# A change to a kernel

A Trainium2 kernel in Tile. Each change is traced through the code before it is run; then its result is given, and at the end why.

## The inputs

From the reference program:

~~~python
D_MODEL = 1024
BATCH = 1
SEQ = 512
DEPTH = 1
HEAD_DIM = 64
MOBA_HEADS = 8
MOBA_BLOCK = 256
MOBA_TOPK = 3
DSA_HEADS = 8
DSA_MAX_TOPK = 256
IDX_HEADS = 8
IDX_DIM = 64
N_GROUPS = 4
EXPERTS_PER_GROUP = 8
N_EXPERTS = N_GROUPS * EXPERTS_PER_GROUP
EXPERT_TOPK = 2
EXPERT_FF = 512
DISPATCH_BLOCK = 256
Q_CHUNK = 128
ROPE_THETA = 10000.0
RMS_EPS = 1e-6
NEG = -1e30
MOBA_WIDTH = MOBA_HEADS * HEAD_DIM
DSA_WIDTH = DSA_HEADS * HEAD_DIM
IDX_SCALE = (IDX_HEADS * IDX_DIM) ** -0.5
IN_SIZES = (MOBA_WIDTH,) * 3 + (DSA_WIDTH,) * 3 + (IDX_HEADS * IDX_DIM, IDX_DIM, IDX_HEADS, D_MODEL, D_MODEL)
IN_COLS = sum(IN_SIZES)
SPLIT_POINTS = tuple(int(v) for v in np.cumsum(IN_SIZES)[:-1])
kernel_name = "hybrid_moba_dsa_hier_moe_block"
_drawn_inputs = setup_inputs
def setup_inputs(seed: int = 0) -> dict:
    key = jax.random.key(seed)
    ks = jax.random.split(key, 16)
    nrm = jax.random.normal
    f32 = jnp.float32
    return {
        "x": nrm(ks[0], (BATCH, SEQ, D_MODEL), f32),
        "g_mix": 1.0 + 0.02 * nrm(ks[1], (DEPTH, D_MODEL), f32),
        "w_in": nrm(ks[2], (DEPTH, D_MODEL, IN_COLS), f32) * D_MODEL ** -0.5,
        "w_proj_a": nrm(ks[3], (DEPTH, MOBA_WIDTH, D_MODEL), f32) * MOBA_WIDTH ** -0.5,
        "w_proj_b": nrm(ks[4], (DEPTH, DSA_WIDTH, D_MODEL), f32) * DSA_WIDTH ** -0.5,
        "w_out": nrm(ks[5], (DEPTH, D_MODEL, D_MODEL), f32) * D_MODEL ** -0.5,
        "g_ffn": 1.0 + 0.02 * nrm(ks[6], (DEPTH, D_MODEL), f32),
        "w_group": nrm(ks[7], (DEPTH, D_MODEL, N_GROUPS), f32) * D_MODEL ** -0.5,
        "b_group": 0.01 * nrm(ks[8], (DEPTH, N_GROUPS), f32),
        "w_expert": nrm(ks[9], (DEPTH, D_MODEL, N_EXPERTS), f32) * D_MODEL ** -0.5,
        "b_expert": 0.01 * nrm(ks[10], (DEPTH, N_EXPERTS), f32),
        "w1": nrm(ks[11], (DEPTH, N_EXPERTS, D_MODEL, EXPERT_FF), f32) * D_MODEL ** -0.5,
        "w3": nrm(ks[12], (DEPTH, N_EXPERTS, D_MODEL, EXPERT_FF), f32) * D_MODEL ** -0.5,
        "w2": nrm(ks[13], (DEPTH, N_EXPERTS, EXPERT_FF, D_MODEL), f32) * EXPERT_FF ** -0.5,
        "g_final": 1.0 + 0.02 * nrm(ks[14], (D_MODEL,), f32),
    }
def setup_inputs(seed=0):
    import zlib
    import numpy as np
    out = dict(_drawn_inputs(seed))
    spreads = {}
    factors = {'g_mix': 2.706, 'b_group': 15.181, 'b_expert': 14.289, 'g_final': 8.255, 'g_ffn': 4.466}
    for name, (base, spread) in spreads.items():
        noise = np.random.default_rng([zlib.crc32(name.encode()), seed]).standard_normal(out[name].shape)
        drawn = base * np.exp(spread * noise) if base else spread * noise
        out[name] = __import__('jax').numpy.asarray(drawn.astype(out[name].dtype))
    for name, factor in factors.items():
        out[name] = (out[name] * factor).astype(out[name].dtype)
    return out
~~~

## The kernel

This version passes the check below. Parts that the changes do not touch are left out, as marked.

~~~python
import math
from contextlib import ExitStack
import numpy as np
import concourse.bass as bass
import concourse.tile as tile
from concourse import mybir
from concourse._compat import with_exitstack
F32 = mybir.dt.float32
F32R = mybir.dt.float32r
BF16 = mybir.dt.bfloat16
I32 = mybir.dt.int32
AF = mybir.ActivationFunctionType
ALU = mybir.AluOpType
AX = mybir.AxisListType
PSUM = bass.MemoryType.PSUM
P = 128
T = 512
D = 1024
NT = T // P
NK = D // P
DH = 64
NH = 8
TOPK = 128
NE = 32
NG = 4
EPG = 8
FF = 512
CAP = 64
CW = 256
EPS = 1e-6
NEG = -1e30
DROP = -3e38
BIGPOS = 1048576.0
IDX_SCALE = (8 * 64) ** -0.5
C_COLS = {}
def _const_block():
    parts = []
    def put(name, a):
        first = sum(p.shape[1] for p in parts)
        C_COLS[name] = (first, a.shape[1])
        parts.append(a.astype(np.float32))
# ... lines 42 to 49 left out
def _rope_block():
    inv = np.power(np.float32(10000.0), -np.arange(0, DH, 2, dtype=np.float32) / np.float32(DH))
    ang = np.arange(T, dtype=np.float32)[None, :] * inv.astype(np.float32)[:, None]
    cs = np.tile(np.cos(ang), (4, 1))
    sn = np.tile(np.sin(ang), (4, 1))
    mask = np.zeros((P, T), np.float32)
    mask[:, T - P:] = np.where(np.arange(P)[None, :] <= np.arange(P)[:, None], 0.0, NEG)
    return np.stack([cs, sn, mask], 1).astype(np.float32)
CONST = _const_block()
ROPE = _rope_block()
CHUNKS = ["qi0", "qi1", "va0", "va1", "qa0", "ka0", "qa1", "ka1", "vb0", "vb1", "qb0", "kb0", "qb1", "kb1",
          "ga0", "ga1", "ga2", "ga3", "gb0", "gb1", "gb2", "gb3"]
BASE = {"qa": 0, "ka": 512, "va": 1024, "qb": 1536, "kb": 2048, "vb": 2560, "qi": 3072, "ki": 3584, "wi": 3648,
        "ga": 3656, "gb": 4680}
def _chunk_cols(name):
    base, n = BASE[name[:2]], int(name[2:])
    if name[0] in "qk":
        heads = base + DH * (4 * n + np.arange(4))[:, None] + np.arange(DH // 2)[None, :]
        return np.concatenate([heads.reshape(-1), heads.reshape(-1) + DH // 2])
    return base + CW * n + np.arange(CW)
N_SLOTS = 14
N_MORE = 3
class Slots:
    def __init__(self):
        self.idle, self.held, self.count = [], {}, 0
    def add(self, pool, n, prefix):
        self.idle += [(pool, f"{prefix}{i}") for i in range(n)]
    def get(self, shape, dtype, name):
        assert self.idle, name
        assert math.prod(shape[1:]) <= 2048, (name, shape)
        place = self.idle.pop(0)
        self.count += 1
        t = place[0].tile(shape, dtype, tag=place[1], name=f"{name}_{self.count}")
        self.held[id(t)] = (place, t)
        return t
    def free(self, *tiles):
        for t in tiles:
            self.idle.append(self.held.pop(id(t))[0])
@with_exitstack
def layer_kernel(ctx: ExitStack, tc: tile.TileContext, xT, x, w_ki, w_ch, w_ab, w_out, g_mix, g_ffn, g_ffnk, g_fin, w_r, b_r,
                 w1, w3, w2, const, rope, out):
    nc = tc.nc
    pe, act, dve, pool, sp = nc.tensor, nc.scalar, nc.vector, nc.gpsimd, nc.sync
    cp = ctx.enter_context(tc.tile_pool(name="cp", bufs=1))
    sm = ctx.enter_context(tc.tile_pool(name="sm", bufs=3))
    big = ctx.enter_context(tc.tile_pool(name="big", bufs=1))
    pm = ctx.enter_context(tc.tile_pool(name="pm", bufs=3, space=PSUM))
    pa = ctx.enter_context(tc.tile_pool(name="pa", bufs=2, space=PSUM))
    pt_ = ctx.enter_context(tc.tile_pool(name="pt_", bufs=2, space=PSUM))
    pb = ctx.enter_context(tc.tile_pool(name="pb", bufs=1, space=PSUM))
    S = Slots()
    S.add(big, N_SLOTS, "s")
    temps = {"r": (ctx.enter_context(tc.tile_pool(name="t2r", bufs=1)), 8)}
    ring, mix = ExitStack(), ExitStack()
    rawp = ring.enter_context(tc.tile_pool(name="rawp", bufs=2, side="right"))
    wp = ring.enter_context(tc.tile_pool(name="wp", bufs=2, side="right"))
    c1 = mix.enter_context(tc.tile_pool(name="c1", bufs=1))
    t2p = mix.enter_context(tc.tile_pool(name="t2p", bufs=1))
    temps["e"], temps["p"] = (t2p, 3), (t2p, 4)
    def t2(shape, dtype=F32, name="t2", tag="r"):
        return temps[tag][0].tile(shape, dtype, tag=tag, name=name, bufs=temps[tag][1])
    def small(shape, name, dtype=F32):
        return sm.tile(shape, dtype, tag=name, name=name)
    def bank(name="mm"):
        return pm.tile([P, 512], F32, tag="mm", name=name)
    def split(hi, lo, raw, eng):
        act.copy(hi, raw)
        eng.tensor_tensor(lo, raw, hi.bitcast(F32), ALU.subtract)
    def load_split(src, cols=CW):
        hi, lo = [wp.tile([P, NK, cols], F32R, tag=n, name=n) for n in ("wh", "wl")]
        for a in range(0, NK, 4):
            raw = rawp.tile([P, 4, cols], F32, tag="raw", name="raw")
            sp.dma_start(out=raw, in_=src[:, a:a + 4])
            split(hi[:, a:a + 4], lo[:, a:a + 4], raw, pool if a else dve)
        return hi, lo
    def load_split_half(src):
        both = S.get([P, 2, 4, CW], F32R, "wab")
        raw = rawp.tile([P, 4, CW], F32, tag="raw", name="raw")
        sp.dma_start(out=raw, in_=src)
        split(both[:, 0], both[:, 1], raw, dve)
        return both
    xg = cp.tile([P, NK], F32, name="xg")
    sp.dma_start(out=xg, in_=g_mix)
# ... lines 133 to 138 left out
        sp.dma_start(out=r, in_=xT[:, k])
# ... lines 140 to 143 left out
    cb = cp.tile([P, CONST.shape[1]], F32, name="cb")
    sp.dma_start(out=cb, in_=const)
    def cst(name):
        a, n = C_COLS[name]
        return cb[:, a:a + n]
    ident, ones = cst("ident"), cst("ones")
    rc = c1.tile([P, 4, T], F32, name="rc")
    cosr, sinr, cmask, rbc = rc[:, 0], rc[:, 1], rc[:, 2], rc[:, 3]
    xtok = [S.get([P, 2, D], F32, "xtok") for _ in range(2)]
    ssq = cp.tile([P, NT], F32, name="ssq")
    rstd = cp.tile([P, NT], F32, name="rstd")
    half = cp.tile([P, NT], F32, name="half")
    dve.memset(half, -0.5)
    junk = S.get([P, 2, D], F32, "junk")
    for t in range(NT):
        xt = xtok[t // 2][:, t % 2]
        sp.dma_start(out=xt, in_=x[t * P:(t + 1) * P])
        act.activation(junk[:, t % 2], xt, AF.Square, accum_out=ssq[:, t:t + 1])
    sp.dma_start(out=rc[:, 0:3], in_=rope)
    dve.tensor_scalar(rstd, ssq, 1.0 / D, EPS, ALU.mult, ALU.add)
    pool.tensor_tensor(rstd, rstd, half, ALU.pow)
    def xk(k, part):
        return (xh if part == 0 else xl)[k // 4][:, k % 4]
    def proj_T(w, col, ps, rows=P):
        hi, lo = w
        for k in range(NK):
            a = hi[:, k, col:col + P]
            pe.matmul(ps, a, xk(k, 0), start=k == 0, stop=False)
            pe.matmul(ps, a, xk(k, 1), start=False, stop=False)
            pe.matmul(ps, lo[:, k, col:col + P], xk(k, 0), start=False, stop=k == NK - 1)
    def rope_apply(na, nb, r1, r2, lo_a, lo_b):
        rows = r1.shape[0]
        t = t2([rows, T], name="rt")
        dve.tensor_tensor(r1, na, cosr[lo_a:lo_a + rows], ALU.mult)
        dve.tensor_tensor(t, nb, sinr[lo_b:lo_b + rows], ALU.mult)
        dve.tensor_tensor(r1, r1, t, ALU.subtract)
        u = t2([rows, T], name="ru")
        dve.tensor_tensor(r2, na, sinr[lo_a:lo_a + rows], ALU.mult)
        dve.tensor_tensor(u, nb, cosr[lo_b:lo_b + rows], ALU.mult)
        dve.tensor_tensor(r2, r2, u, ALU.add)
    def split2(r):
        rows = r.shape[0]
        h = t2([rows, T], F32R, "rh")
        l = t2([rows, T], F32R, "rl")
        split(h, l, r, pool)
        return h, l
    def rope_split(pa_, pb_, rows=P, lo_b=0):
        r1, r2 = t2([rows, T], name="r1"), t2([rows, T], name="r2")
        rope_apply(pa_, pb_, r1, r2, 0, lo_b)
        return split2(r1) + split2(r2)
    def two_blocks(w):
        psa, psb = bank(), bank()
        proj_T(w, 0, psa)
        proj_T(w, P, psb)
        return psa, psb
    def q_quad(name, ps=None):
        psa, psb = ps or two_blocks(load_split(w_ch[CHUNKS.index(name)]))
        qs = S.get([P, 4, T], F32R, "q" + name)
        h1, l1, h2, l2 = rope_split(psa, psb)
        for j in range(4):
            src = slice(32 * j, 32 * j + 32)
            h0, l0 = (0, 64) if j % 2 == 0 else (64, 0)
            for a, r in ((h0, h1), (h0 + 32, h2), (l0, l1), (l0 + 32, l2)):
                move(qs[a:a + 32, j], r[src])
        return qs
    def k_quad(name, klo, ofs):
        psa, psb = two_blocks(load_split(w_ch[CHUNKS.index(name)]))
        ks = S.get([P, 4, T], F32R, "k" + name)
        h1, l1, h2, l2 = rope_split(psa, psb)
        for j in range(4):
            src = slice(32 * j, 32 * j + 32)
            for a, r in ((0, h1), (32, h2), (64, h1), (96, h2)):
                move(ks[a:a + 32, j], r[src])
            a = 64 * (j % 2)
            move(klo[a:a + 32, ofs + j // 2], l1[src])
            move(klo[a + 32:a + 64, ofs + j // 2], l2[src])
        return ks
    def v_proj(name):
# ... lines 222 to 233 left out
        return v
    def move(dst, src):
        sp.dma_start(out=dst.bitcast(F32), in_=src.bitcast(F32))
    kst = S.get([P, 4, T], F32R, "kst")
# ... lines 238 to 240 left out
    rps = pb.tile([P, 512], F32, tag="o", name="rps")
# ... lines 242 to 256 left out
    wi = c1.tile([P, NT, NH], F32, name="wi")
    tp = pt_.tile([P, 512], F32, tag="tr", name="tp")
# ... lines 259 to 263 left out
    for i in range(1, NT):
        bias_b[i] = c1.tile([P, (i + 1) * P], F32, name=f"bias{i}")
    def idx_scores(i):
        n = (i + 1) * P
        sc = bias_b[i]
        for h in range(NH):
            qs = qis[h // 4][:, h % 4, i * P:(i + 1) * P]
            a = 64 * (h % 2)
            ps = pa.tile([P, 512], F32, tag="sc", name="ips")
# ... lines 273 to 278 left out
    def topk_steps(i):
        sc = bias_b[i]
        for _ in range(TOPK // 8):
            m8 = small([P, 8], "m8")
            dve.max(m8, sc)
            dve.match_replace(sc, m8, sc, DROP)
            yield
        dve.tensor_scalar(sc, sc, DROP / 2, NEG, ALU.is_gt, ALU.mult)
# ... lines 287 to 289 left out
    def topk_all():
        for i in range(1, NT):
            yield from topk_steps(i)
            yield
    topk = topk_all()
    def side(gen, n):
        for _ in range(n):
            if next(gen, "end") == "end":
                return
    def attend(qs, ks, klo, kofs, v, h0, ops, bias_of, pr):
        for i in range(NT):
# ... lines 301 to 303 left out
            for s in range(2):
                j = 2 * pr + s
                a = 64 * s
                ps = pa.tile([P, 512], F32, tag="sc", name="ps")
# ... lines 308 to 316 left out
                tr = pt_.tile([P, 512], F32, tag="tr", name="tr")
# ... lines 318 to 327 left out
    def causal(i):
        return cmask[:, T - (i + 1) * P:]
    def sparse(i):
        return cmask[:, T - P:] if i == 0 else bias_b[i]
    def attend_quad(quad, v, bias_of, oh, ol):
        qs, ks, klo, kofs, n = quad
        for pr in range(2):
            ops = pb.tile([P, 512], F32, tag="o", name="ops")
            attend(qs, ks, klo, kofs, v, 4 * n, ops, bias_of, pr)
            act.copy(oh[:, 2 * n + pr], ops)
            dve.tensor_tensor(ol[:, 2 * n + pr], ops, oh[:, 2 * n + pr].bitcast(F32), ALU.subtract)
    def quads(name, n, klo):
        return (q_quad(f"q{name}{n}"), k_quad(f"k{name}{n}", klo, 2 * n), klo, 2 * n, n)
# ... lines 341 to 358 left out
    attend_quad(qd2, vb, sparse, *oT["b"])
    def branch(name, half, n):
        wg = load_split(w_ch[CHUNKS.index(f"g{name}{n}")])
        wo = load_split_half(w_ab[half, n])
# ... lines 363 to 383 left out
        for c, g, py in branch("a", 0, n):
# ... lines 385 to 389 left out
        for c, g, py in branch("b", 1, n):
# ... lines 391 to 397 left out
    more = ctx.enter_context(tc.tile_pool(name="more", bufs=1, reuse_waits="tile"))
    S.add(more, N_MORE, "m")
    gff = S.get([P, D], F32, "gff")
    sp.dma_start(out=gff, in_=g_ffn)
    wr = cp.tile([P, NK, NG + NE], F32, name="wr")
    br = cp.tile([P, NG + NE], F32, name="br")
    gfk = cp.tile([P, NK], F32, name="gfk")
    sp.dma_start(out=wr, in_=w_r)
    sp.dma_start(out=br, in_=b_r)
    sp.dma_start(out=gfk, in_=g_ffnk)
    for k in range(NK):
        dve.tensor_scalar(wr[:, k], wr[:, k], gfk[:, k:k + 1], None, ALU.mult)
    x2 = [S.get([P, 2, D], F32, "x2") for _ in range(2)]
    def x2t(t):
        return x2[t // 2][:, t % 2]
    for t in range(NT):
        sp.dma_start(out=x2t(t), in_=x[t * P:(t + 1) * P])
    def x2_chunk(n, w, t):
        hi, lo = w
        ps = bank()[:, :CW]
        sl = slice(t * P, (t + 1) * P)
        for k in range(NK):
            a = mh[k // 4][:, k % 4, sl]
            pe.matmul(ps, a, hi[:, k], start=k == 0, stop=False)
            pe.matmul(ps, a, lo[:, k], start=False, stop=False)
            pe.matmul(ps, ml[k // 4][:, k % 4, sl], hi[:, k], start=False, stop=k == NK - 1)
        o = x2t(t)[:, n * CW:(n + 1) * CW]
        dve.tensor_tensor(o, ps, o, ALU.add)
    def halves():
        for e in range(0, NE, 2):
            for m in range(3):
                for part in range(2):
                    for s in range(2):
                        yield e + s, m, part
    todo = list(halves())
    have = {}
    def fetch(n):
        for _ in range(n):
            if not todo or not S.idle:
                return
            e, m, part = todo.pop(0)
            t = S.get([P, 2048], F32, "we")
            src = (w1, w3, w2)[m][e].rearrange("(p k) f -> p (k f)", p=P)
            sp.dma_start(out=t, in_=src[:, part * 2048:(part + 1) * 2048])
            have[e, m, part] = t
    def spend(e, m, part):
        S.free(have.pop((e, m, part)))
        fetch(1)
    E = cp.tile([P, NT, NE], F32, name="E")
    G = cp.tile([P, NT, NE], F32, name="G")
    pos = cp.tile([P, NT, NE], F32, name="pos")
    ecum = cp.tile([P, NE], F32, name="ecum")
    rs2 = cp.tile([P, NT], F32, name="rs2")
    dve.memset(ecum, 0.0)
    iota = cst("iota")
    h2h = [S.get([P, 2, NK, P], F32R, "h2h") for _ in range(2)]
    h2l = [S.get([P, 2, NK, P], F32R, "h2l") for _ in range(2)]
    def first_max(v, n, tag):
        m = small([P, 1], "m" + tag)
        dve.tensor_reduce(m, v, AX.X, ALU.max)
        o = small([P, n], "o" + tag)
        dve.tensor_scalar(o, v, m, -1024.0, ALU.is_ge, ALU.mult)
        dve.tensor_tensor(o, o, iota[:, :n], ALU.add)
        f = small([P, 1], "f" + tag)
        dve.tensor_reduce(f, o, AX.X, ALU.min)
        dve.tensor_scalar(o, o, f, None, ALU.is_equal)
        return m, o
    def inv_rms(dst, src):
        s1 = small([P, 1], "ss")
        junk = t2([P, D], BF16, name="junk")
        act.activation(junk, src, AF.Square, accum_out=s1)
        dve.tensor_scalar(s1, s1, 1.0 / D, EPS, ALU.mult, ALU.add)
        pool.tensor_tensor(dst, s1, half[:, 0:1], ALU.pow)
    def route(t):
        xt = x2t(t)
        inv_rms(rs2[:, t:t + 1], xt)
        lps = pb.tile([P, 512], F32, tag="o", name="lps")
        for a in range(2):
            tr = pa.tile([P, 512], F32, tag="sc", name="xtr")
# ... lines 477 to 481 left out
            for k in range(4):
                pe.matmul(lps[:NG + NE, :P], wr[:, 4 * a + k], xs[:, k], start=a + k == 0, stop=a + k == 4)
        lt = t2([P, P], name="lt")
        dve.tensor_copy(lt[:NG + NE], lps[:NG + NE, :P])
        lq = pt_.tile([P, 512], F32, tag="tr", name="lq")
        pe.transpose(lq[:, :NG + NE], lt[:NG + NE], ident[:NG + NE, :NG + NE])
        lg = small([P, NG + NE], "lg")
        dve.scalar_tensor_tensor(lg, lq[:, :NG + NE], rs2[:, t:t + 1], br, ALU.mult, ALU.add)
        gm, g1 = first_max(lg[:, :NG], NG, "g")
        d4 = small([P, NG], "d4")
        gs = small([P, 1], "gs")
        dve.tensor_scalar(d4, lg[:, :NG], gm, None, ALU.subtract)
        act.activation(d4, d4, AF.Exp, accum_out=gs)
        dve.tensor_scalar(g1, g1, 1.0, -NEG, ALU.subtract, ALU.mult)
        el = small([P, NG, EPG], "el")
        dve.tensor_tensor(el, lg[:, NG:].rearrange("p (g e) -> p g e", g=NG),
                          g1.unsqueeze(2).to_broadcast([P, NG, EPG]), ALU.add)
        el = el.rearrange("p g e -> p (g e)")
        m1, o1 = first_max(el, NE, "e1")
        dve.scalar_tensor_tensor(el, o1, DROP, el, ALU.mult, ALU.add)
        m2, o2 = first_max(el, NE, "e2")
        e2 = small([P, 1], "e2")
        dve.tensor_tensor(e2, m2, m1, ALU.subtract)
        act.activation(e2, e2, AF.Exp)
        w1_, w2_ = small([P, 1], "w1_"), small([P, 1], "w2_")
        dve.scalar_tensor_tensor(w1_, e2, 1.0, gs, ALU.add, ALU.mult)
        dve.reciprocal(w1_, w1_)
        dve.tensor_tensor(w2_, w1_, e2, ALU.mult)
        dve.tensor_tensor(E[:, t], o1, o2, ALU.add)
        dve.tensor_scalar(G[:, t], o1, w1_, None, ALU.mult)
        dve.scalar_tensor_tensor(G[:, t], o2, w2_, G[:, t], ALU.mult, ALU.add)
        pps = pt_.tile([P, 512], F32, tag="tr", name="pps")
# ... lines 514 to 518 left out
        for a in range(2):
# ... lines 520 to 528 left out
    ordered = ExitStack()
    ordered.enter_context(tc.manual_schedule(engines={mybir.EngineType.SP}))
    ws = [load_split(w_out[n]) for n in range(2)]
    fetch(3)
# ... lines 533 to 537 left out
    ws = ws[2:]
# ... lines 539 to 547 left out
    t2m = ctx.enter_context(tc.tile_pool(name="t2m", bufs=1, side="right", reuse_waits="tile"))
    more2 = ctx.enter_context(tc.tile_pool(name="more2", bufs=1, side="right", reuse_waits="tile"))
    S.add(more2, N_MORE, "n")
    temps["m"] = (t2m, 6)
    cps = pt_.tile([P, 512], F32, tag="tr", name="cps")
    pe.matmul(cps[:, :NE], ones, ecum, start=True, stop=True)
    cmax = cp.tile([P, 1], F32, name="cmax")
    dve.tensor_reduce(cmax, cps[:, :NE], AX.X, ALU.max)
    cint = cp.tile([P, 1], I32, name="cint")
    dve.tensor_copy(cint, cmax)
    slot = cst("slot")
    def one_hot(dst, e, n, nt0, nt, shift=None):
        dve.tensor_tensor(dst, slot.unsqueeze(1).unsqueeze(1).to_broadcast([P, nt, n, CAP]),
                          pos[:, nt0:nt0 + nt, e:e + n].unsqueeze(3).to_broadcast([P, nt, n, CAP]), ALU.is_equal)
    def gather(sel, width):
        xs = S.get([P, NK, width], F32, "xs")
        per = 512 // width
        for a in range(NK // per):
            ps = bank("gps")
            for b in range(per):
                k = a * per + b
                for t in range(NT):
                    o = ps[:, b * width:(b + 1) * width]
                    pe.matmul(o, h2h[t // 2][:, t % 2, k], sel(t), start=t == 0, stop=False)
                    pe.matmul(o, h2l[t // 2][:, t % 2, k], sel(t), start=False, stop=t == NT - 1)
            act.copy(xs[:, a * per:(a + 1) * per], ps.rearrange("p (k s) -> p k s", k=per))
        return xs
    def pair_mlp(xs, first, gate, weights, spent, ne=2):
        rows = CAP * ne
        ps1, ps3 = pa.tile([P, 512], F32, tag="sc", name="h1"), pa.tile([P, 512], F32, tag="sc", name="h3")
        for m, ps in ((0, ps1), (1, ps3)):
            for part in range(2):
                for k in range(4):
                    for s in range(ne):
                        c = first + CAP * s
                        pe.matmul(ps[CAP * s:CAP * s + CAP], xs[:, 4 * part + k, c:c + CAP],
                                  weights(s, m, part)[:, k * FF:(k + 1) * FF], start=part + k == 0,
                                  stop=part + k == 4)
                for s in range(ne):
                    spent(s, m, part)
        a = t2([P, FF], name="silu", tag="m")
        act.activation(a[:rows], ps1[:rows], AF.Silu)
        dve.scalar_tensor_tensor(a[:rows], a[:rows], gate[:rows], ps3[:rows], ALU.mult, ALU.mult)
        tr = pt_.tile([P, 512], F32, tag="tr", name="htr")
        av = a.rearrange("s (p k) -> s p k", k=4)
        for k in range(4):
            pe.transpose(tr[:, k * rows:(k + 1) * rows], av[:rows, :, k], ident[:rows, :rows])
        hT = t2([P, 4, rows], name="hT", tag="m")
        act.copy(hT, tr[:, :4 * rows].rearrange("p (k s) -> p k s", k=4))
        ys = [bank("y0"), bank("y1")]
        for part in range(2):
            for k in range(2):
                for hf in range(2):
                    for s in range(ne):
                        c = k * D + hf * 512
                        pe.matmul(ys[hf][CAP * s:CAP * s + CAP], hT[:, 2 * part + k, CAP * s:CAP * s + CAP],
                                  weights(s, 2, part)[:, c:c + 512], start=part + k == 0, stop=part + k == 2)
            for s in range(ne):
                spent(s, 2, part)
        out_ = []
        for hf in range(2):
            yh, yl = t2([P, 512], F32R, name="yh"), t2([P, 512], F32R, name="yl")
            act.copy(yh[:rows], ys[hf][:rows])
            dve.tensor_tensor(yl[:rows], ys[hf][:rows], yh[:rows].bitcast(F32), ALU.subtract)
            out_.append((yh[:rows], yl[:rows]))
        return out_
    def combine(selT, y):
        rows = selT.shape[0]
        for t in range(NT):
            for hf in range(2):
                ps = bank("cps")
                sl = selT[:, t * P:(t + 1) * P]
                pe.matmul(ps, sl, y[hf][0], start=True, stop=False)
                pe.matmul(ps, sl, y[hf][1], start=False, stop=True)
                o = x2t(t)[:, hf * 512:(hf + 1) * 512]
                dve.tensor_tensor(o, ps, o, ALU.add)
    def transposed(gsel, width):
        tr = pt_.tile([P, 512], F32, tag="tr", name="gtr")
        for t in range(NT):
            pe.transpose(tr[:width, t * P:(t + 1) * P], gsel[:, t], ident)
        selT = t2([P, T], F32R, name="selT", tag="m")
        gate = small([P, 1], "gate")
        dve.tensor_scalar(selT[:width], tr[:width], 0.0, None, ALU.not_equal)
        dve.tensor_reduce(gate[:width], tr[:width], AX.X, ALU.max)
        return selT[:width], gate
    fetch(len(S.idle) - 1)
    for e in range(0, NE, 4):
        sel = [t2([P, 2, 4, CAP], F32R, name="sel") for _ in range(2)]
        for a in range(2):
            one_hot(sel[a], e, 4, 2 * a, 2)
        xs = gather(lambda t: sel[t // 2][:, t % 2].rearrange("p e s -> p (e s)"), 4 * CAP)
        for q in range(2):
            gsel = t2([P, NT, 2, CAP], name="gsel", tag="m")
            for a in range(2):
                dve.tensor_tensor(gsel[:, 2 * a:2 * a + 2], sel[a][:, :, 2 * q:2 * q + 2].bitcast(F32),
                                  G[:, 2 * a:2 * a + 2, e + 2 * q:e + 2 * q + 2].unsqueeze(3).to_broadcast([P, 2, 2, CAP]),
                                  ALU.mult)
            selT, gate = transposed(gsel.rearrange("p t e s -> p t (e s)"), P)
            e0 = e + 2 * q
            y = pair_mlp(xs, 2 * CAP * q, gate, lambda s, m, part: have[e0 + s, m, part],
                         lambda s, m, part: spend(e0 + s, m, part))
            combine(selT, y)
        S.free(xs)
    ordered.close()
    S.free(*[have.pop(k) for k in list(have)])
    rv = nc.values_load(cint[0:1, 0:1], min_val=0, max_val=T)
    with tc.If(rv > CAP):
        ecur = cp.tile([P, 1], F32, name="ecur")
        pe_, ge_ = cp.tile([P, NT], F32, name="pe_"), cp.tile([P, NT], F32, name="ge_")
        oh = cp.tile([P, NE], F32, name="oh")
        tmp = cp.tile([P, NT, NE], F32, name="tmp")
        dve.memset(ecur, 0.0)
        with tc.For_i(0, NE, 1) as ev:
# ... lines 661 to 668 left out
            for m in range(3):
                for part in range(2):
                    wt[m, part] = S.get([P, 2048], F32, "wf")
                    src = (w1, w3, w2)[m].rearrange("e (p k) f -> e p (k f)", p=P)
                    sp.dma_start(out=wt[m, part],
                                 in_=src[bass.ds(ev, 1), :, part * 2048:(part + 1) * 2048].rearrange("e p c -> p (e c)"))
            for r in range(1, T // CAP):
                dve.tensor_scalar(pe_, pe_, float(CAP), None, ALU.subtract)
                sel = t2([P, NT, CAP], F32R, name="fsel")
                dve.tensor_tensor(sel, slot.unsqueeze(1).to_broadcast([P, NT, CAP]),
                                  pe_.unsqueeze(2).to_broadcast([P, NT, CAP]), ALU.is_equal)
                xs = gather(lambda t: sel[:, t], CAP)
                gsel = t2([P, NT, CAP], name="fgsel")
                dve.tensor_tensor(gsel, sel.bitcast(F32), ge_.unsqueeze(2).to_broadcast([P, NT, CAP]), ALU.mult)
                selT, gate = transposed(gsel, CAP)
                y = pair_mlp(xs, 0, gate, lambda s, m, part: wt[m, part], lambda s, m, part: None, ne=1)
                combine(selT, y)
                S.free(xs)
            S.free(*wt.values())
    gfn = S.get([P, D], F32, "gfn")
    sp.dma_start(out=gfn, in_=g_fin)
    for t in range(NT):
        xt = x2t(t)
        r = small([P, 1], "fin")
        inv_rms(r, xt)
        for a in range(2):
            sl = slice(a * 512, (a + 1) * 512)
            o = t2([P, 512], name="fo")
            dve.scalar_tensor_tensor(o, xt[:, sl], r, gfn[:, sl], ALU.mult, ALU.mult)
            sp.dma_start(out=out[t * P:(t + 1) * P, sl], in_=o)
def host_layout(inputs):
    f = {k: np.asarray(v) for k, v in inputs.items()}
    w_in = f["w_in"][0]
    def pk(a, nk):
        return np.ascontiguousarray(a.reshape(nk, P, -1).transpose(1, 0, 2))
    ki = np.zeros((D, P), np.float32)
    ki[:, :DH + NH] = w_in[:, BASE["ki"]:BASE["ki"] + DH + NH]
    ab = np.stack([np.stack([pk(f[n][0][:, c * CW:(c + 1) * CW], 4) for c in range(4)]) for n in ("w_proj_a", "w_proj_b")])
    return {
        "xT": pk(f["x"][0].T, NK), "x": f["x"][0], "w_ki": pk(ki, NK),
        "w_ch": np.stack([pk(w_in[:, _chunk_cols(n)], NK) for n in CHUNKS]),
        "w_ab": ab, "w_out": np.stack([pk(f["w_out"][0][:, c * CW:(c + 1) * CW], NK) for c in range(4)]),
        "g_mix": np.ascontiguousarray(f["g_mix"][0].reshape(NK, P).T),
        "g_ffnk": np.ascontiguousarray(f["g_ffn"][0].reshape(NK, P).T),
        "g_ffn": np.broadcast_to(f["g_ffn"][0], (P, D)).copy(), "g_fin": np.broadcast_to(f["g_final"], (P, D)).copy(),
        "w_r": pk(np.concatenate([f["w_group"][0], f["w_expert"][0]], 1), NK),
        "b_r": np.broadcast_to(np.concatenate([f["b_group"][0], f["b_expert"][0]])[None], (P, 36)).copy(),
        "w1": f["w1"][0], "w3": f["w3"][0], "w2": f["w2"][0], "const": CONST, "rope": ROPE,
    }
ORDER = ["xT", "x", "w_ki", "w_ch", "w_ab", "w_out", "g_mix", "g_ffn", "g_ffnk", "g_fin", "w_r", "b_r", "w1", "w3", "w2", "const",
         "rope"]
def kernel(**inputs):
# ... lines 721 to 727 left out
    for name in ORDER:
        a = laid[name]
        arrays[f"in_{name}_dram"] = a
        args.append(nc.dram_tensor(f"in_{name}_dram", a.shape, _mybir.dt.from_np(a.dtype), kind="ExternalInput").ap())
    args.append(nc.dram_tensor("out_0_dram", (T, D), F32, kind="ExternalOutput").ap())
# ... lines 733 to 737 left out
~~~

## The check

Each version is built for the chip and then run in the instruction-level simulator with its race detector on. The run must end, and the outputs must be finite and agree with the reference within bounds. A version can fail by a data race, a semaphore race, a deadlock, NaN or inf, wrong values, a read of memory that it has not written, or a refusal by the build. The simulator fills memory that was never written with NaN and refuses most reads of bytes that still belong to an earlier tile. Tile gives a tile its slot at its first write; tiles of one tag take their slots in the order in which the code first writes them, while other ready work may be reordered; a deadlock over slots is found when the kernel is built.

## Change 1, to the kernel above

~~~diff
--- before.py
+++ after.py
@@ -9,6 +9,7 @@
 F32R = mybir.dt.float32r
 BF16 = mybir.dt.bfloat16
 I32 = mybir.dt.int32
+U32 = mybir.dt.uint32
 AF = mybir.ActivationFunctionType
 ALU = mybir.AluOpType
 AX = mybir.AxisListType
@@ -24,6 +25,7 @@
 NE = 32
 NG = 4
 EPG = 8
+NL = 40
 FF = 512
 CAP = 64
 CW = 256
@@ -99,13 +101,13 @@
     pb = ctx.enter_context(tc.tile_pool(name="pb", bufs=1, space=PSUM))
     S = Slots()
     S.add(big, N_SLOTS, "s")
-    temps = {"r": (ctx.enter_context(tc.tile_pool(name="t2r", bufs=1)), 8)}
     ring, mix = ExitStack(), ExitStack()
     rawp = ring.enter_context(tc.tile_pool(name="rawp", bufs=2, side="right"))
     wp = ring.enter_context(tc.tile_pool(name="wp", bufs=2, side="right"))
     c1 = mix.enter_context(tc.tile_pool(name="c1", bufs=1))
     t2p = mix.enter_context(tc.tile_pool(name="t2p", bufs=1))
-    temps["e"], temps["p"] = (t2p, 3), (t2p, 4)
+    t2r = ring.enter_context(tc.tile_pool(name="t2r", bufs=1, side="right"))
+    temps = {"r": (t2r, 8), "e": (t2p, 3), "p": (t2p, 4)}
     def t2(shape, dtype=F32, name="t2", tag="r"):
         return temps[tag][0].tile(shape, dtype, tag=tag, name=name, bufs=temps[tag][1])
     def small(shape, name, dtype=F32):
@@ -397,21 +399,24 @@
     mix.close()
     more = ctx.enter_context(tc.tile_pool(name="more", bufs=1, reuse_waits="tile"))
     S.add(more, N_MORE, "m")
-    gff = S.get([P, D], F32, "gff")
-    sp.dma_start(out=gff, in_=g_ffn)
-    wr = cp.tile([P, NK, NG + NE], F32, name="wr")
-    br = cp.tile([P, NG + NE], F32, name="br")
+    ordered = ExitStack()
+    ordered.enter_context(tc.manual_schedule(engines={mybir.EngineType.SP}))
+    ws = [load_split(w_out[n]) for n in range(2)]
+    x2 = [S.get([P, 2, D], F32, "x2") for _ in range(2)]
+    def x2t(t):
+        return x2[t // 2][:, t % 2]
+    for t in range(NT):
+        sp.dma_start(out=x2t(t), in_=x[t * P:(t + 1) * P])
+    wr = cp.tile([P, NK, NL], F32, name="wr")
+    br = cp.tile([P, NL], F32, name="br")
     gfk = cp.tile([P, NK], F32, name="gfk")
     sp.dma_start(out=wr, in_=w_r)
     sp.dma_start(out=br, in_=b_r)
     sp.dma_start(out=gfk, in_=g_ffnk)
     for k in range(NK):
         dve.tensor_scalar(wr[:, k], wr[:, k], gfk[:, k:k + 1], None, ALU.mult)
-    x2 = [S.get([P, 2, D], F32, "x2") for _ in range(2)]
-    def x2t(t):
-        return x2[t // 2][:, t % 2]
-    for t in range(NT):
-        sp.dma_start(out=x2t(t), in_=x[t * P:(t + 1) * P])
+    gff = S.get([P, D], F32, "gff")
+    sp.dma_start(out=gff, in_=g_ffn)
     def x2_chunk(n, w, t):
         hi, lo = w
         ps = bank()[:, :CW]
@@ -431,14 +436,20 @@
                         yield e + s, m, part
     todo = list(halves())
     have = {}
+    def load_half(dst, src, part, by_columns=False):
+        if by_columns:
+            src = src.rearrange("(p k) f -> p k f", p=P)[:, :, part * 512:(part + 1) * 512]
+            sp.dma_start(out=dst.rearrange("p (k f) -> p k f", k=4), in_=src)
+        else:
+            src = src.rearrange("(p k) f -> p (k f)", p=P)
+            sp.dma_start(out=dst, in_=src[:, part * 2048:(part + 1) * 2048])
     def fetch(n):
         for _ in range(n):
             if not todo or not S.idle:
                 return
             e, m, part = todo.pop(0)
             t = S.get([P, 2048], F32, "we")
-            src = (w1, w3, w2)[m][e].rearrange("(p k) f -> p (k f)", p=P)
-            sp.dma_start(out=t, in_=src[:, part * 2048:(part + 1) * 2048])
+            load_half(t, (w1, w3, w2)[m][e], part, m == 2 and e >= NE - 2)
             have[e, m, part] = t
     def spend(e, m, part):
         S.free(have.pop((e, m, part)))
@@ -452,16 +463,6 @@
     iota = cst("iota")
     h2h = [S.get([P, 2, NK, P], F32R, "h2h") for _ in range(2)]
     h2l = [S.get([P, 2, NK, P], F32R, "h2l") for _ in range(2)]
-    def first_max(v, n, tag):
-        m = small([P, 1], "m" + tag)
-        dve.tensor_reduce(m, v, AX.X, ALU.max)
-        o = small([P, n], "o" + tag)
-        dve.tensor_scalar(o, v, m, -1024.0, ALU.is_ge, ALU.mult)
-        dve.tensor_tensor(o, o, iota[:, :n], ALU.add)
-        f = small([P, 1], "f" + tag)
-        dve.tensor_reduce(f, o, AX.X, ALU.min)
-        dve.tensor_scalar(o, o, f, None, ALU.is_equal)
-        return m, o
     def inv_rms(dst, src):
         s1 = small([P, 1], "ss")
         junk = t2([P, D], BF16, name="junk")
@@ -480,42 +481,48 @@
             xs = t2([P, 4, P], name="xs")
             act.copy(xs, tr.rearrange("p (k q) -> p k q", k=4))
             for k in range(4):
-                pe.matmul(lps[:NG + NE, :P], wr[:, 4 * a + k], xs[:, k], start=a + k == 0, stop=a + k == 4)
+                pe.matmul(lps[:NL, :P], wr[:, 4 * a + k], xs[:, k], start=a + k == 0, stop=a + k == 4)
         lt = t2([P, P], name="lt")
-        dve.tensor_copy(lt[:NG + NE], lps[:NG + NE, :P])
+        dve.tensor_copy(lt[:NL], lps[:NL, :P])
         lq = pt_.tile([P, 512], F32, tag="tr", name="lq")
-        pe.transpose(lq[:, :NG + NE], lt[:NG + NE], ident[:NG + NE, :NG + NE])
-        lg = small([P, NG + NE], "lg")
-        dve.scalar_tensor_tensor(lg, lq[:, :NG + NE], rs2[:, t:t + 1], br, ALU.mult, ALU.add)
-        gm, g1 = first_max(lg[:, :NG], NG, "g")
-        d4 = small([P, NG], "d4")
-        gs = small([P, 1], "gs")
-        dve.tensor_scalar(d4, lg[:, :NG], gm, None, ALU.subtract)
-        act.activation(d4, d4, AF.Exp, accum_out=gs)
-        dve.tensor_scalar(g1, g1, 1.0, -NEG, ALU.subtract, ALU.mult)
+        pe.transpose(lq[:, :NL], lt[:NL], ident[:NL, :NL])
+        lg = small([P, NL], "lg")
+        dve.scalar_tensor_tensor(lg, lq[:, :NL], rs2[:, t:t + 1], br, ALU.mult, ALU.add)
+        gv, gi = small([P, 8], "gv"), small([P, 8], "gi", U32)
+        dve.max(gv, lg[:, :8])
+        dve.max_index(gi, gv, lg[:, :8])
+        pen = small([P, NG], "pen")
+        dve.tensor_scalar(pen, iota[:, :NG], gi[:, 0:1], NEG, ALU.not_equal, ALU.mult)
         el = small([P, NG, EPG], "el")
-        dve.tensor_tensor(el, lg[:, NG:].rearrange("p (g e) -> p g e", g=NG),
-                          g1.unsqueeze(2).to_broadcast([P, NG, EPG]), ALU.add)
+        dve.tensor_tensor(el, lg[:, 8:].rearrange("p (g e) -> p g e", g=NG),
+                          pen.unsqueeze(2).to_broadcast([P, NG, EPG]), ALU.add)
         el = el.rearrange("p g e -> p (g e)")
-        m1, o1 = first_max(el, NE, "e1")
-        dve.scalar_tensor_tensor(el, o1, DROP, el, ALU.mult, ALU.add)
-        m2, o2 = first_max(el, NE, "e2")
-        e2 = small([P, 1], "e2")
-        dve.tensor_tensor(e2, m2, m1, ALU.subtract)
-        act.activation(e2, e2, AF.Exp)
-        w1_, w2_ = small([P, 1], "w1_"), small([P, 1], "w2_")
-        dve.scalar_tensor_tensor(w1_, e2, 1.0, gs, ALU.add, ALU.mult)
-        dve.reciprocal(w1_, w1_)
-        dve.tensor_tensor(w2_, w1_, e2, ALU.mult)
-        dve.tensor_tensor(E[:, t], o1, o2, ALU.add)
-        dve.tensor_scalar(G[:, t], o1, w1_, None, ALU.mult)
-        dve.scalar_tensor_tensor(G[:, t], o2, w2_, G[:, t], ALU.mult, ALU.add)
+        ev_, ei = small([P, 8], "ev"), small([P, 8], "ei", U32)
+        dve.max(ev_, el)
+        dve.max_index(ei, ev_, el)
+        o1 = small([P, NE], "o1")
+        dve.tensor_scalar(o1, iota, ei[:, 0:1], None, ALU.is_equal)
+        dve.scalar_tensor_tensor(E[:, t], iota, ei[:, 1:2], o1, ALU.is_equal, ALU.add)
         pps = pt_.tile([P, 512], F32, tag="tr", name="pps")
         pe.matmul(pps[:, :NE], cst("tri"), E[:, t], start=True, stop=t == 0)
         if t > 0:
             pe.matmul(pps[:, :NE], ones, ecum, start=False, stop=True)
         dve.scalar_tensor_tensor(pos[:, t], E[:, t], -BIGPOS, pps[:, :NE], ALU.mult, ALU.add)
         dve.tensor_tensor(ecum, ecum, E[:, t], ALU.add)
+        d4, gs = small([P, NG], "d4"), small([P, 1], "gs")
+        dve.tensor_scalar(d4, lg[:, :NG], gv[:, 0:1], None, ALU.subtract)
+        act.activation(d4, d4, AF.Exp, accum_out=gs)
+        e2 = small([P, 1], "e2")
+        dve.tensor_tensor(e2, ev_[:, 1:2], ev_[:, 0:1], ALU.subtract)
+        act.activation(e2, e2, AF.Exp)
+        g1, g2 = small([P, 1], "g1"), small([P, 1], "g2")
+        dve.scalar_tensor_tensor(g1, e2, 1.0, gs, ALU.add, ALU.mult)
+        dve.reciprocal(g1, g1)
+        dve.tensor_tensor(g2, g1, e2, ALU.mult)
+        o2, ef = small([P, NE], "o2"), small([P, 1], "ef")
+        dve.tensor_copy(ef, ei[:, 1:2])
+        dve.tensor_scalar(o2, iota, ef, g2, ALU.is_equal, ALU.mult)
+        dve.scalar_tensor_tensor(G[:, t], o1, g1, o2, ALU.mult, ALU.add)
         for a in range(2):
             hn = t2([P, 512], name="hn")
             sl = slice(a * 512, (a + 1) * 512)
@@ -526,10 +533,7 @@
             lo = h2l[t // 2][:, t % 2, :, q].rearrange("p k q -> p q k")
             act.copy(ho, hv)
             dve.tensor_tensor(lo, hv, ho.bitcast(F32), ALU.subtract)
-    ordered = ExitStack()
-    ordered.enter_context(tc.manual_schedule(engines={mybir.EngineType.SP}))
-    ws = [load_split(w_out[n]) for n in range(2)]
-    fetch(3)
+    fetch(2)
     for n in range(2):
         for t in range(NT):
             x2_chunk(n, ws[n], t)
@@ -548,7 +552,10 @@
     t2m = ctx.enter_context(tc.tile_pool(name="t2m", bufs=1, side="right", reuse_waits="tile"))
     more2 = ctx.enter_context(tc.tile_pool(name="more2", bufs=1, side="right", reuse_waits="tile"))
     S.add(more2, N_MORE, "n")
-    temps["m"] = (t2m, 6)
+    temps.update({n: (t2m, b) for n, b in (("sel", 2), ("gsel", 1), ("selT", 2), ("silu", 1), ("hT", 1), ("yh", 2),
+                                           ("yl", 2))})
+    gfn = t2m.tile([P, D], F32, name="gfn")
+    sp.dma_start(out=gfn, in_=g_fin)
     cps = pt_.tile([P, 512], F32, tag="tr", name="cps")
     pe.matmul(cps[:, :NE], ones, ecum, start=True, stop=True)
     cmax = cp.tile([P, 1], F32, name="cmax")
@@ -556,23 +563,21 @@
     cint = cp.tile([P, 1], I32, name="cint")
     dve.tensor_copy(cint, cmax)
     slot = cst("slot")
-    def one_hot(dst, e, n, nt0, nt, shift=None):
+    def one_hot(dst, e, n, nt0, nt):
         dve.tensor_tensor(dst, slot.unsqueeze(1).unsqueeze(1).to_broadcast([P, nt, n, CAP]),
                           pos[:, nt0:nt0 + nt, e:e + n].unsqueeze(3).to_broadcast([P, nt, n, CAP]), ALU.is_equal)
-    def gather(sel, width):
-        xs = S.get([P, NK, width], F32, "xs")
+    def gather(xs, sel, width):
         per = 512 // width
         for a in range(NK // per):
             ps = bank("gps")
-            for b in range(per):
-                k = a * per + b
-                for t in range(NT):
+            for t in range(NT):
+                for b in range(per):
+                    k = a * per + b
                     o = ps[:, b * width:(b + 1) * width]
-                    pe.matmul(o, h2h[t // 2][:, t % 2, k], sel(t), start=t == 0, stop=False)
-                    pe.matmul(o, h2l[t // 2][:, t % 2, k], sel(t), start=False, stop=t == NT - 1)
+                    pe.matmul(o, h2h[t // 2][:, t % 2, k], sel(t), start=t + b == 0, stop=False, skip_group_check=True)
+                    pe.matmul(o, h2l[t // 2][:, t % 2, k], sel(t), start=False, stop=t == NT - 1, skip_group_check=True)
             act.copy(xs[:, a * per:(a + 1) * per], ps.rearrange("p (k s) -> p k s", k=per))
-        return xs
-    def pair_mlp(xs, first, gate, weights, spent, ne=2):
+    def mlp_up(xs, first, gate, weights, spent, ne=2):
         rows = CAP * ne
         ps1, ps3 = pa.tile([P, 512], F32, tag="sc", name="h1"), pa.tile([P, 512], F32, tag="sc", name="h3")
         for m, ps in ((0, ps1), (1, ps3)):
@@ -585,15 +590,22 @@
                                   stop=part + k == 4)
                 for s in range(ne):
                     spent(s, m, part)
-        a = t2([P, FF], name="silu", tag="m")
+        a = t2([P, FF], name="silu", tag="silu")
         act.activation(a[:rows], ps1[:rows], AF.Silu)
         dve.scalar_tensor_tensor(a[:rows], a[:rows], gate[:rows], ps3[:rows], ALU.mult, ALU.mult)
         tr = pt_.tile([P, 512], F32, tag="tr", name="htr")
         av = a.rearrange("s (p k) -> s p k", k=4)
         for k in range(4):
             pe.transpose(tr[:, k * rows:(k + 1) * rows], av[:rows, :, k], ident[:rows, :rows])
-        hT = t2([P, 4, rows], name="hT", tag="m")
+        hT = t2([P, 4, rows], name="hT", tag="hT")
         act.copy(hT, tr[:, :4 * rows].rearrange("p (k s) -> p k s", k=4))
+        return hT
+    def y_split(ps, rows):
+        yh, yl = t2([P, 512], F32R, name="yh", tag="yh"), t2([P, 512], F32R, name="yl", tag="yl")
+        split(yh[:rows], yl[:rows], ps[:rows], dve)
+        return yh[:rows], yl[:rows]
+    def mlp_down(hT, weights, spent, ne=2):
+        rows = CAP * ne
         ys = [bank("y0"), bank("y1")]
         for part in range(2):
             for k in range(2):
@@ -604,54 +616,25 @@
                                   weights(s, 2, part)[:, c:c + 512], start=part + k == 0, stop=part + k == 2)
             for s in range(ne):
                 spent(s, 2, part)
-        out_ = []
-        for hf in range(2):
-            yh, yl = t2([P, 512], F32R, name="yh"), t2([P, 512], F32R, name="yl")
-            act.copy(yh[:rows], ys[hf][:rows])
-            dve.tensor_tensor(yl[:rows], ys[hf][:rows], yh[:rows].bitcast(F32), ALU.subtract)
-            out_.append((yh[:rows], yl[:rows]))
-        return out_
-    def combine(selT, y):
-        rows = selT.shape[0]
+        return [y_split(ps, rows) for ps in ys]
+    def combine(selT, y, hf):
         for t in range(NT):
-            for hf in range(2):
-                ps = bank("cps")
-                sl = selT[:, t * P:(t + 1) * P]
-                pe.matmul(ps, sl, y[hf][0], start=True, stop=False)
-                pe.matmul(ps, sl, y[hf][1], start=False, stop=True)
-                o = x2t(t)[:, hf * 512:(hf + 1) * 512]
-                dve.tensor_tensor(o, ps, o, ALU.add)
+            ps = bank("cps")
+            sl = selT[:, t * P:(t + 1) * P]
+            pe.matmul(ps, sl, y[0], start=True, stop=False)
+            pe.matmul(ps, sl, y[1], start=False, stop=True)
+            o = x2t(t)[:, hf * 512:(hf + 1) * 512]
+            dve.tensor_tensor(o, ps, o, ALU.add)
     def transposed(gsel, width):
         tr = pt_.tile([P, 512], F32, tag="tr", name="gtr")
         for t in range(NT):
             pe.transpose(tr[:width, t * P:(t + 1) * P], gsel[:, t], ident)
-        selT = t2([P, T], F32R, name="selT", tag="m")
+        selT = t2([P, T], F32R, name="selT", tag="selT")
         gate = small([P, 1], "gate")
         dve.tensor_scalar(selT[:width], tr[:width], 0.0, None, ALU.not_equal)
         dve.tensor_reduce(gate[:width], tr[:width], AX.X, ALU.max)
         return selT[:width], gate
-    fetch(len(S.idle) - 1)
-    for e in range(0, NE, 4):
-        sel = [t2([P, 2, 4, CAP], F32R, name="sel") for _ in range(2)]
-        for a in range(2):
-            one_hot(sel[a], e, 4, 2 * a, 2)
-        xs = gather(lambda t: sel[t // 2][:, t % 2].rearrange("p e s -> p (e s)"), 4 * CAP)
-        for q in range(2):
-            gsel = t2([P, NT, 2, CAP], name="gsel", tag="m")
-            for a in range(2):
-                dve.tensor_tensor(gsel[:, 2 * a:2 * a + 2], sel[a][:, :, 2 * q:2 * q + 2].bitcast(F32),
-                                  G[:, 2 * a:2 * a + 2, e + 2 * q:e + 2 * q + 2].unsqueeze(3).to_broadcast([P, 2, 2, CAP]),
-                                  ALU.mult)
-            selT, gate = transposed(gsel.rearrange("p t e s -> p t (e s)"), P)
-            e0 = e + 2 * q
-            y = pair_mlp(xs, 2 * CAP * q, gate, lambda s, m, part: have[e0 + s, m, part],
-                         lambda s, m, part: spend(e0 + s, m, part))
-            combine(selT, y)
-        S.free(xs)
-    ordered.close()
-    S.free(*[have.pop(k) for k in list(have)])
-    rv = nc.values_load(cint[0:1, 0:1], min_val=0, max_val=T)
-    with tc.If(rv > CAP):
+    def rest_of_tokens():
         ecur = cp.tile([P, 1], F32, name="ecur")
         pe_, ge_ = cp.tile([P, NT], F32, name="pe_"), cp.tile([P, NT], F32, name="ge_")
         oh = cp.tile([P, NE], F32, name="oh")
@@ -666,36 +649,87 @@
             dve.tensor_reduce(ge_, tmp, AX.X, ALU.add)
             dve.tensor_scalar(ecur, ecur, 1.0, None, ALU.add)
             wt = {}
-            for m in range(3):
-                for part in range(2):
+            def weights(s, m, part):
+                if (m, part) not in wt:
                     wt[m, part] = S.get([P, 2048], F32, "wf")
                     src = (w1, w3, w2)[m].rearrange("e (p k) f -> e p (k f)", p=P)
-                    sp.dma_start(out=wt[m, part],
-                                 in_=src[bass.ds(ev, 1), :, part * 2048:(part + 1) * 2048].rearrange("e p c -> p (e c)"))
+                    sp.dma_start(out=wt[m, part], in_=src[bass.ds(ev, 1), :, part * 2048:(part + 1) * 2048].rearrange(
+                        "e p c -> p (e c)"))
+                return wt[m, part]
+            def spent(s, m, part):
+                S.free(wt.pop((m, part)))
             for r in range(1, T // CAP):
                 dve.tensor_scalar(pe_, pe_, float(CAP), None, ALU.subtract)
-                sel = t2([P, NT, CAP], F32R, name="fsel")
+                sel = t2([P, NT, CAP], F32R, name="fsel", tag="sel")
                 dve.tensor_tensor(sel, slot.unsqueeze(1).to_broadcast([P, NT, CAP]),
                                   pe_.unsqueeze(2).to_broadcast([P, NT, CAP]), ALU.is_equal)
-                xs = gather(lambda t: sel[:, t], CAP)
-                gsel = t2([P, NT, CAP], name="fgsel")
+                xs = t2([P, NK, CAP], name="fxs", tag="yh")
+                gather(xs, lambda t: sel[:, t], CAP)
+                gsel = t2([P, NT, CAP], name="fgsel", tag="gsel")
                 dve.tensor_tensor(gsel, sel.bitcast(F32), ge_.unsqueeze(2).to_broadcast([P, NT, CAP]), ALU.mult)
                 selT, gate = transposed(gsel, CAP)
-                y = pair_mlp(xs, 0, gate, lambda s, m, part: wt[m, part], lambda s, m, part: None, ne=1)
-                combine(selT, y)
-                S.free(xs)
-            S.free(*wt.values())
-    gfn = S.get([P, D], F32, "gfn")
-    sp.dma_start(out=gfn, in_=g_fin)
+                hT = mlp_up(xs, 0, gate, weights, spent, ne=1)
+                for hf, y in enumerate(mlp_down(hT, weights, spent, ne=1)):
+                    combine(selT, y, hf)
+    rv = None
+    fetch(len(S.idle) - 1)
+    xs = None
+    for pr in range(NE // 2):
+        e0, q = 2 * pr, pr % 2
+        def prepare(e):
+            sel = t2([P, NT, 4, CAP], F32R, name="sel", tag="sel")
+            for t in range(NT):
+                one_hot(sel[:, t:t + 1], e, 4, t, 1)
+            xs = S.get([P, NK, 4 * CAP], F32, "xs")
+            gather(xs, lambda t: sel[:, t].rearrange("p e s -> p (e s)"), 4 * CAP)
+            return sel, xs
+        if pr == 0:
+            sel, xs = prepare(0)
+        if pr == NE // 2 - 1:
+            ordered.close()
+            rv = nc.values_load(cint[0:1, 0:1], min_val=0, max_val=T)
+            with tc.If(rv > CAP):
+                rest_of_tokens()
+        gsel = t2([P, NT, 2, CAP], name="gsel", tag="gsel")
+        for a in range(2):
+            dve.tensor_tensor(gsel[:, 2 * a:2 * a + 2], sel[:, 2 * a:2 * a + 2, 2 * q:2 * q + 2].bitcast(F32),
+                              G[:, 2 * a:2 * a + 2, e0:e0 + 2].unsqueeze(3).to_broadcast([P, 2, 2, CAP]), ALU.mult)
+        selT, gate = transposed(gsel.rearrange("p t e s -> p t (e s)"), P)
+        def weights(s, m, part):
+            return have[e0 + s, m, part]
+        def spent(s, m, part):
+            spend(e0 + s, m, part)
+        hT = mlp_up(xs, 2 * CAP * q, gate, weights, spent)
+        if q == 1 and pr < NE // 2 - 1:
+            S.free(xs)
+            sel, xs = prepare(e0 + 2)
+        if pr < NE // 2 - 1:
+            for hf, y in enumerate(mlp_down(hT, weights, spent)):
+                combine(selT, y, hf)
+    part_sum = [[small([P, 1], f"ps{hf}{t}") for t in range(NT)] for hf in range(2)]
+    for hf in range(2):
+        ps = bank("y")
+        for k in range(4):
+            for s in range(2):
+                pe.matmul(ps[CAP * s:CAP * s + CAP], hT[:, k, CAP * s:CAP * s + CAP],
+                          weights(s, 2, hf)[:, k * 512:(k + 1) * 512], start=k == 0, stop=k == 3)
+        for s in range(2):
+            spent(s, 2, hf)
+        combine(selT, y_split(ps, P), hf)
+        for t in range(NT):
+            junk = t2([P, 512], name="junk", tag="gsel")
+            act.activation(junk, x2t(t)[:, hf * 512:(hf + 1) * 512], AF.Square, accum_out=part_sum[hf][t])
+            if hf == 0:
+                dve.tensor_scalar(part_sum[0][t], part_sum[0][t], 1.0 / D, EPS, ALU.mult, ALU.add)
     for t in range(NT):
-        xt = x2t(t)
         r = small([P, 1], "fin")
-        inv_rms(r, xt)
+        dve.scalar_tensor_tensor(r, part_sum[1][t], 1.0 / D, part_sum[0][t], ALU.mult, ALU.add)
+        pool.tensor_tensor(r, r, half[:, 0:1], ALU.pow)
+        o = t2([P, D], name="fo", tag="sel")
         for a in range(2):
             sl = slice(a * 512, (a + 1) * 512)
-            o = t2([P, 512], name="fo")
-            dve.scalar_tensor_tensor(o, xt[:, sl], r, gfn[:, sl], ALU.mult, ALU.mult)
-            sp.dma_start(out=out[t * P:(t + 1) * P, sl], in_=o)
+            dve.scalar_tensor_tensor(o[:, sl], x2t(t)[:, sl], r, gfn[:, sl], ALU.mult, ALU.mult)
+            sp.dma_start(out=out[t * P:(t + 1) * P, sl], in_=o[:, sl])
 def host_layout(inputs):
     f = {k: np.asarray(v) for k, v in inputs.items()}
     w_in = f["w_in"][0]
@@ -711,8 +745,9 @@
         "g_mix": np.ascontiguousarray(f["g_mix"][0].reshape(NK, P).T),
         "g_ffnk": np.ascontiguousarray(f["g_ffn"][0].reshape(NK, P).T),
         "g_ffn": np.broadcast_to(f["g_ffn"][0], (P, D)).copy(), "g_fin": np.broadcast_to(f["g_final"], (P, D)).copy(),
-        "w_r": pk(np.concatenate([f["w_group"][0], f["w_expert"][0]], 1), NK),
-        "b_r": np.broadcast_to(np.concatenate([f["b_group"][0], f["b_expert"][0]])[None], (P, 36)).copy(),
+        "w_r": pk(np.concatenate([f["w_group"][0], np.zeros((D, 4), np.float32), f["w_expert"][0]], 1), NK),
+        "b_r": np.broadcast_to(np.concatenate([f["b_group"][0], np.full(4, NEG, np.float32), f["b_expert"][0]]),
+                               (P, NL)).copy(),
         "w1": f["w1"][0], "w3": f["w3"][0], "w2": f["w2"][0], "const": CONST, "rope": ROPE,
     }
 ORDER = ["xT", "x", "w_ki", "w_ch", "w_ab", "w_out", "g_mix", "g_ffn", "g_ffnk", "g_fin", "w_r", "b_r", "w1", "w3", "w2", "const",
~~~

### Trace

1. The hunks, in order.
- Constants: `U32` and `NL = 40` added.
- Pools: `t2r` (tag "r", 8 slots) moves from the left side to `ring`, right side.
- `ordered` and the first two `load_split(w_out[n])` move ahead of the `x2`, `wr`, `br`, `gfk`, `gff` loads; `wr` and `br` become 40 wide.
- `load_half`: w2 of experts 30 and 31 is loaded by column halves.
- `route`: `first_max` is replaced by `dve.max` and `dve.max_index`; the weights are computed later.
- `fetch(3)` becomes `fetch(2)`; `temps["m"]` gives way to seven tags; `gfn` goes to `t2m`.
- `gather`: loops exchanged, one start per bank. `pair_mlp` is split in two; `combine` takes one half.
- The overflow block becomes `rest_of_tokens`, run before the last pair, one weight slot at a time.
- The last down projection goes half by half, with partial sums of squares.
- Host `w_r`, `b_r` padded.

2. Pool lifetime. Does anything still ask for tag "r" after the ring closes? After `t2m`, every printed `t2` call names "sel", "gsel", "selT", "silu", "hT", "yh" or "yl", all in `temps.update`. `inv_rms`, which uses "r", is called only in `route`. The ring's close and the last `route` calls fall in omitted lines, so their order cannot be seen; no printed line contradicts route first.

3. Right-side space. Ring: raw 2 x 4 KiB, wh and wl 4 x 8 KiB, t2r 8 x 2 KiB, 56 KiB. Afterwards: sel 2 x 4 (`fo` is also 4 KiB), gsel 2, selT 4, silu 2, hT 2, yh 4, yl 4, gfn 4, together 30 KiB, plus `more2` 24 KiB: 54 KiB. The left loses 16 KiB. The small tags roughly balance. Space closes.

4. Does the earlier manual SP order close a cycle? The SP order is w_out 0 and 1, x2, wr, br, gfk, gff, two halves, later w_out chunks and halves, gfn, more halves. The wp slots wait for earlier `branch` readers, raw slots for splits on ACT, DVE and Pool, x2 slots for tiles already freed in code. `gfn` waits for ring tiles, whose users and their loads precede it. Every wait points backwards in code order, so no cycle appears.

5. Router padding. The host gives 4 group columns, 4 zeros, 32 experts; `pk` makes [128, 8, 40]. Bias columns 4..7 are -1e30. The matmul writes 40 partitions, `lt[:NL]` is fully written, and the transpose uses `ident[:40, :40]`. Experts start at `lg[:, 8:]`, matching. `dve.max` sees eight values; tied pads occupy only the lower places, and only `gi[:, 0:1]` is used. The penalty is 0 or -1e30; the chosen group has exactly eight experts, so the top eight of `el` are those, and index places 0 and 1 are real. Values remain finite.

6. Are the uint32 scalars legal? `gi[:, 0:1]` with immediate NEG, and `ei` columns, are single pointer scalars; the Trainium skill, on DVE scalar operands, says a pointer scalar may have its own dtype and is converted to fp32, while two in one instruction must share one. The only instruction with two pointers uses `ef`, a float copy, with `g2`: both F32. Indices below 32 are exact. Whether `iota` counts from 0 lies in `_const_block`, partly left out; its width must suit `iota[:, :32]`.

7. Routing weights. g1 = 1/((1+e2) gs), g2 = g1 e2, G = o1 g1 + o2, as before. E is o1 plus the second one-hot. `ecum` is read by the matmul before its update. The exp of `d4` covers only the four real groups.

8. Gather with one start. Width 256, per 2: at t=0, b=0 start clears the bank's bits and writes columns 0..255; its h2l matmul adds. At b=1, start is false: do stale bits cause accumulation? The bank was cleared over all four quadrants (M=128) and only columns 0..255 set, so b=1 overwrites, then adds. This is the `first_mm`-once idiom in the Trainium skill's PSUM page. At t=3 all add and stop. Width 64, per 8: same with eight column groups.

9. Slots. Does `weights` in the overflow find an idle slot? Pools give 14+3+3 = 20. Seen persistent: x2 2, h2h 2, h2l 2. Provided the omitted lines free `gff`, mh and ml, 14 remain; the fetch leaves one, which xs takes, and 13 hold halves. After pr=14, 180 of 192 are spent and 12 held: 20-6-1-12 = 1 idle. The overflow asks for one, frees it by `spent`, then asks again, so one suffices. `S.free(xs)` stands before the call `prepare(e0 + 2)` and so precedes the `S.get` in `prepare`, so that closes too.

10. Tags inside the If. The outer `sel` (experts 28..31) remains live for pr=15. Tag "sel" has two slots; the other held experts 24..27, last read at pr=13, so it is free and every inner `sel` can reuse it. Slots come from a free pool, not strict rotation. `fxs` takes a "yh" slot: yh0 takes the other, yh1 waits for `mlp_up` to finish with `fxs`, earlier in code. Then `combine` releases both. The two y banks plus one cps make the three "mm" banks. No wait points forward.

11. Moved overflow. It adds to x2 before the last pair; addition commutes and x2 dependences are tracked. It uses pos, G, h2h, h2l, all final. `ordered.close()` comes first, as it did.

12. Last pair. `load_half` gives dst[p, k*512+f] = w2[4p+k, part*512+f]. `hT[:, k]` holds a[s, 4p+k], from `av[:rows, :, k]`. The final matmul pairs `hT[:, k]` with `[:, k*512:(k+1)*512]` of part hf: correct. Only `m == 2 and e >= 30` gets this layout, and pr=15 skips `mlp_down`, so nobody reads it the other way. The s=0 and s=1 groups lie in different quadrants. Closures hold e0=30, and `selT`, `hT` are pr=15's.

13. Norm. After combine for hf=0 the first half of x2 is final; part_sum[0] = s0/D + EPS, then r = s1/D + that, power -0.5. Eight separate tags avoid slot waits. `junk` reuses "gsel" after the transposes. `fo` in "sel" waits for its two stores at the third token tile; those need only earlier work.

14. Weighing. No step reached a fault. The riskiest new access is the gather's start-less first write to later columns, closed by `start=t + b == 0` clearing the whole bank first; next is the single idle slot for "wf", which depends on frees in unprinted lines. What remains uncertain is omitted text: the ring's close, `iota`, and the frees. The forecast is a pass.

Verdict before the run: it passes the check (chance of passing: 77 in 100).

### Result

The version deadlocked.

~~~text
DeadlockException: Deadlock detected!
Tile fsel_7491 (needed by I-7465, BassTileConditionalBlock from kernel.py::691) is waiting for a slot of tag 'sel' of pool 't2m' (bufs=2); only 1 of that tag's slots is held (by sel_7170), but this control-flow block can't start until as many are free as its body uses.
If the tiles on a line above must be live at the same time, raise bufs= for their tag or give some of them another tag.
  line 768, in kernel: with _tile.TileContext(nc, schedule_with_timeline_sim=True) as tc:
~~~

## Trying a fix

The message says that the conditional block cannot start: `fsel_7491` in its body wants tag 'sel' of `t2m` (bufs=2) while `sel_7170` holds one slot. `prepare` at pr=13 writes `sel` for experts 28 to 31, and pr=15 reads it for `gsel` after `rest_of_tokens()`. The body unrolls seven `fsel` tiles per expert, so its use of that tag counts as both slots. The held one is released only by code after the block. Step 10 took one free slot to be enough. Moving the block before the last pair, with `fsel` on "sel", set this off. A repair can give `fsel` a tag with nothing live across the block. A third "sel" slot might be counted into the body's use too. The body's other `t2m` tags hold no outer tile there.

~~~diff
--- before.py
+++ after.py
@@ -553,5 +553,5 @@
     more2 = ctx.enter_context(tc.tile_pool(name="more2", bufs=1, side="right", reuse_waits="tile"))
     S.add(more2, N_MORE, "n")
-    temps.update({n: (t2m, b) for n, b in (("sel", 2), ("gsel", 1), ("selT", 2), ("silu", 1), ("hT", 1), ("yh", 2),
+    temps.update({n: (t2m, b) for n, b in (("sel", 2), ("fsel", 1), ("gsel", 1), ("selT", 2), ("silu", 1), ("hT", 1), ("yh", 2),
                                            ("yl", 2))})
     gfn = t2m.tile([P, D], F32, name="gfn")
@@ -661,5 +661,5 @@
             for r in range(1, T // CAP):
                 dve.tensor_scalar(pe_, pe_, float(CAP), None, ALU.subtract)
-                sel = t2([P, NT, CAP], F32R, name="fsel", tag="sel")
+                sel = t2([P, NT, CAP], F32R, name="fsel", tag="fsel")
                 dve.tensor_tensor(sel, slot.unsqueeze(1).to_broadcast([P, NT, CAP]),
                                   pe_.unsqueeze(2).to_broadcast([P, NT, CAP]), ALU.is_equal)
~~~

The body no longer asks for "sel", so `sel_7170` can stay live across the block. One "fsel" slot suffices: each round's `fsel` is last read by its `gather` and `fgsel`, before the next round's first write. It adds 1 KiB, 55 KiB against the ring's 56 KiB. The remaining risk is a second fault behind this one, such as another tag of the block or the numerics of the moved overflow; it weighs less than the cure. Chance of passing: 84 in 100.

The patched version passed the check.

The run confirms that "sel" held the block back and that no later fault stops the check; the patched version was not run on a chip. The patch cures the fault for the check and keeps the moved block. It costs 1 KiB per partition, and with a single "fsel" slot a round's one-hot waits for the previous round's gather and `fgsel`. A third "sel" slot was not tried.

## Why change 1 failed

The deciding rule, stated by the message, is that a control-flow block starts only when as many of a tag's slots are free as its body uses for the tiles it first writes; here the slot of `sel_7170`, whose last reader is written after the block, cannot be among them. Before the change the block stood after the pair loop, when no `sel` was still to be read, and its `fsel` tiles had the pool tag "r".

On a chip. The build stops while the instructions are being ordered, so no program exists and nothing reaches a chip.

The trace in hindsight. Step 10 went wrong. It found the facts, that the outer `sel` stays live for pr=15 and that one slot is free, then concluded "every inner `sel` can reuse it" and "No wait points forward". That treats the tiles in the If as asking for slots one at a time, as straight-line code does. Whether a block must find its slots free at entry was not asked. The printed warning was a reader, the last `gsel`, placed after a block whose body writes the same tag as the tile it reads.

Step 9 also takes the "wf" slots one at a time, but there one idle slot is enough: `spent` gives each place back to `Slots` before the next `S.get`, so here every "wf" tile gets the same tag, in a pool with bufs=1, and the body uses only that one slot. Its count of one idle slot rests on the stated assumption about frees, and the patched version keeps that code and passes, so the check meets no fault there. Step 14 ranked the gather as riskiest and missed the tag shared across the block. The byte totals of step 3 recount correctly: 56 KiB before, 30 plus 24 after.

To carry over. When a control-flow block stands where a tile is live across it, check each tag in which its body first writes tiles: as many slots as those tiles use must be free at entry, without waiting for a reader that runs after the block.
